# A change to a kernel

A Trainium2 kernel in raw Bass. Each change is traced through the code before it is run; then its result is given, and at the end why.

## The inputs

From the reference program:

~~~python
D_MODEL = 1024
BATCH = 1
SEQ = 1024
DEPTH = 2
HEAD_DIM = 64
ROPE_THETA = 10000.0
RMS_EPS = 1e-6
MIX_HALF = D_MODEL // 2
A_HEADS = MIX_HALF // HEAD_DIM
A_KV_HEADS = 2
IDX_HEADS = 8
IDX_DIM = 64
DSA_TOPK = 256
Q_BLOCK = 128
B_HEAD_DIM = 128
B_HEADS = MIX_HALF // B_HEAD_DIM
B_CHUNK = 64
C_WIDTH = MIX_HALF
C_BLOCKS = 8
C_BLOCK_W = C_WIDTH // C_BLOCKS
CONV_WIDTH = 4
RG_C = 8.0
D_HEADS = MIX_HALF // HEAD_DIM
D_KV_HEADS = 2
WINDOW = 128
MLP_HIDDEN = 4 * D_MODEL
N_EVEN = (DEPTH + 1) // 2
N_ODD = DEPTH // 2
EVEN_SPLITS = (A_HEADS * HEAD_DIM, A_KV_HEADS * HEAD_DIM, A_KV_HEADS * HEAD_DIM,
               IDX_HEADS * IDX_DIM, IDX_DIM, IDX_HEADS,
               MIX_HALF, MIX_HALF, MIX_HALF, MIX_HALF)
ODD_SPLITS = (C_WIDTH, C_WIDTH, D_HEADS * HEAD_DIM, D_KV_HEADS * HEAD_DIM, D_KV_HEADS * HEAD_DIM)
kernel_name = 'hybrid_dsa_hgrn2_rglru_swa_trunk'
~~~

The reference program's inputs, by name, type and shape:

~~~text
x: float32 [1, 1024, 1024]
positions: int32 [1, 1024]
norm_mix_g: float32 [2, 1024]
norm_mlp_g: float32 [2, 1024]
even_w_in: float32 [1, 1024, 3400]
even_w_out: float32 [1, 1024, 1024]
a_q_norm_g: float32 [1, 64]
a_k_norm_g: float32 [1, 64]
b_lb_logits: float32 [2, 512]
b_out_norm_g: float32 [1, 128]
odd_w_in: float32 [1, 1024, 1792]
odd_w_out: float32 [1, 1024, 1024]
c_conv_w: float32 [1, 4, 512]
c_conv_b: float32 [1, 512]
c_rgate_w: float32 [1, 8, 64, 64]
c_rgate_b: float32 [1, 512]
c_igate_w: float32 [1, 8, 64, 64]
c_igate_b: float32 [1, 512]
c_lambda: float32 [1, 512]
d_q_norm_g: float32 [1, 64]
d_k_norm_g: float32 [1, 64]
d_sinks: float32 [1, 8]
mlp_w_up: float32 [2, 1024, 4096]
mlp_w_down: float32 [2, 4096, 1024]
~~~

## The kernel

This version passes the check below. Parts that the changes do not touch are left out, as marked.

~~~python
from contextlib import ExitStack
import math
import numpy as np
import concourse.bass as bass
from concourse import mybir
ALU = mybir.AluOpType
ACT = mybir.ActivationFunctionType
AX_X = mybir.AxisListType.X
F32 = mybir.dt.float32
F32R = mybir.dt.float32r
BF16 = mybir.dt.bfloat16
F16 = mybir.dt.float16
# ... lines 13 to 16 left out
P = 128
S = 1024
D = 1024
T = S // P
KC = D // P
HT = S // 2
HID = 4 * D
HD = 64
# ... lines 25 to 31 left out
MLP_UNITS, MLP_SUMS = S_UNITS * S_ITERS + 8, S_SUMS * S_ITERS + 16
# ... lines 33 to 35 left out
C_G, C_X, D_Q, D_K, D_V = 0, 512, 1024, 1536, 1664
# ... lines 37 to 49 left out
    def link(self, instruction):
        self.wait(self.mark(instruction))
def build(nc, a, inv_freq, out):
    with ExitStack() as ctx:
        base = (nc.sbuf_base + 31) // 32 * 32
        KB = 1024
        def at(name, off, shape, dt=F32):
            return nc.alloc_sbuf_tensor_at(name, shape, dt, offset=base + off)
        def sem(name):
            return ctx.enter_context(nc.semaphore(name))
        R_H, R_WH, R_WL, R_RAW, R_X, R_U, R_C = 0, 64 * KB, 96 * KB, 128 * KB, 136 * KB, 168 * KB, 200 * KB
        M1, M2 = R_WH + 16 * KB, R_WL + 16 * KB
# ... lines 62 to 79 left out
        def const(name, cols, dt=F32, size=4):
# ... lines 81 to 84 left out
        ident, head_ones, rot = const("ident", 128), const("head_ones", 128), const("rot", 128)
        lmask = at("lmask", co[0], [P, 7, P], I8)
        cbias = const("cbias", 256)
# ... lines 88 to 90 left out
        epsc, onec = const("epsc", 1), const("onec", 1)
# ... lines 92 to 106 left out
        SCOFF = [0, 128]
# ... lines 108 to 115 left out
        def small(name, cols, dt=F32):
# ... lines 117 to 156 left out
        chosen = {q: at(f"chosen{q}", R_X + 4 * SCOFF[q - 1], [P, (q + 1) * P], BF16) for q in range(2, T)}
        RING = 4
        cl = at("cl", R_U, [P, RING, 512])
        acc = at("acc", R_U + 8 * KB, [P, 2, 512])
        klT = at("klT", R_U + 12 * KB, [P, 512])
        St = at("St", R_U + 14 * KB, [P, 512])
        ek = at("ek", R_C, [P, 512])
        qe = at("qe", R_C + 2 * KB, [P, 512])
        oc = at("oc", R_X, [P, 4, S])
        dqT = at("dqT", R_U + 16 * KB, [P, 4, S])
        aa, th, ii0, rc = (at(n, R_X + (16 + 4 * i) * KB, [P, S]) for i, n in enumerate(("aa", "th", "ii0", "rc")))
        xc0, xc1, rr, ii1 = (at(n, R_U + 4 * i * KB, [P, S]) for i, n in enumerate(("xc0", "xc1", "rr", "ii1")))
# ... lines 169 to 181 stand in the diff
        diag1 = at("diag1", R_C, [P, 3, 512], BF16)
        identb1 = at("identb1", R_C + 3 * KB, [P, P + 2], BF16)
        nearb1 = at("nearb1", R_C + 3 * KB + 512, [P, 2 * P], BF16)
        gw = at("gw", R_C, [P, 8, P])
        ub = at("ub", R_C, [P, 2, HT])
        ps = ctx.enter_context(nc.psum_tensor("ps", [P, 8, 512], F32))
        signs = at("signs", R_X, [P, 1024], I8)
        scr_v = nc.dram_tensor("scr_v", (P, T, 512), F32, kind="Internal").ap()
        scr_g = nc.dram_tensor("scr_g", (P, 4, S), F32, kind="Internal").ap()
        scr_x = nc.dram_tensor("scr_x", (P, T, D), F32, kind="Internal").ap()
        scr_cs = nc.dram_tensor("scr_cs", (P, 2, S), F32, kind="Internal").ap()
        w0 = a["even_w_in"][0].rearrange("(k p) c -> p k c", p=P)
        w1 = a["odd_w_in"][0].rearrange("(k p) c -> p k c", p=P)
        def halves(ap, dt, which):
            return ap.bitcast(dt)[:, which::2]
        def cols(w, c):
            return [(slice(0, P), w[:, :, c:c + P])]
        def head_pair(w, c):
            return [(slice(0, HD), w[:, :, c:c + HD]), (slice(HD, P), w[:, :, c + 4 * HD:c + 5 * HD])]
        MIX0 = [("iq", j, cols(w0, I_Q + j * P)) for j in range(4)]
        MIX0 += [("ik", 0, cols(w0, I_K))]
        MIX0 += [("aq", j, head_pair(w0, A_Q + j * HD)) for j in range(4)]
        MIX0 += [("ak", 0, cols(w0, A_K)), ("av", 0, cols(w0, A_V))]
        MIX0 += [(n, j, cols(w0, c + j * P)) for n, c in (("bq", B_Q), ("bf", B_F), ("bi", B_I), ("bg", B_G))
                 for j in range(4)]
# ... lines 207 to 214 stand in the diff
        U_MLP0 = U_OUT0 + N_OUT
        U_MIX1 = U_MLP0 + MLP_UNITS
        U_OUT1 = U_MIX1 + len(MIX1)
# ... lines 218 to 277 left out
        att = {n: sem(n) for n in (
            "k_hi", "k_lo", "v_hi", "v_lo", "blanks", "q_turned", "q_scaled", "q_hi", "q_lo",
            "mx_done", "mx_read", "m_ready", "diag_ready", "st_done", "p_hi", "p_lo", "pv_done",
            "o_copied", "o_norm", "o_hi", "o_lo")}
# ... lines 282 to 284 left out
        q_copied = [[sem(f"q_copied{l}_{i}") for i in range(n)] for l, n in enumerate((2, 3))]
# ... lines 286 to 292 left out
        N_VALUES = 2 * (1 + 4 + 1)
# ... lines 294 to 325 left out
        H_MLP1 = H_MIX1 + 2 * len(MIX1)
# ... lines 327 to 329 left out
        ROPE0 = [(k, j, hf) for k, j, _ in MIX0 if k in ("iq", "ik", "aq", "ak") for hf in range(2)]
        ROPE1 = [(k, j, hf) for k, j, _ in MIX1 if k in ("dq", "dk") for hf in range(2)]
# ... lines 332 to 378 left out
        TILES = [[(q, g, kb) for q in range(T) for g in range(2) for kb in key_blocks(l, q)] for l in range(2)]
# ... lines 380 to 382 left out
        LAG, N_QUERY_BUFS = 2, (2, 3)
# ... lines 384 to 390 left out
        EARLIER = [dict.fromkeys(att, 0), dict.fromkeys(att, 2 * T)]
        EARLIER[1].update(k_hi=2, k_lo=2, v_hi=1, v_lo=1, blanks=1)
# ... lines 393 to 419 left out
        def query_cols(q):
            return slice(q * P, (q + 1) * P)
        def half(g):
            return slice(g * HD, g * HD + HD)
# ... lines 424 to 426 left out
        def by_head(ap):
            return ap.rearrange("p (h c) -> p h c", h=4)
        def block_outputs(layer, q, g=None):
# ... lines 430 to 440 left out
        def _(sp):
            def load_unit(n, pieces):
                if n >= 2:
                    sp.wait_ge(w_ready, n - 1)
                dst = w_raw[:, n % 2, :].rearrange("p (k c) -> p k c", k=KC)
# ... lines 446 to 465 left out
            for r, n in ((R_AQ, "a_q_norm_g"), (R_AK, "a_k_norm_g"), (R_DQ, "d_q_norm_g"), (R_DK, "d_k_norm_g")):
                sp.dma_start(crow[r:r + 1, :].rearrange("p (t c) -> p t c", t=2),
                             a[n].unsqueeze(1).to_broadcast((1, 2, HD))).then_inc(const_landed, 16)
            sp.dma_start(posi[:], a["positions"].to_broadcast((P, S))).then_inc(const_landed, 16)
            sp.dma_start(invf[:], inv_freq).then_inc(const_landed, 16)
            sp.dma_start(sinkb[:], a["d_sinks"].to_broadcast((P, 8))).then_inc(const_landed, 16)
# ... lines 472 to 478 left out
            def load_out(first, w, units):
                for j in units:
# ... lines 481 to 485 left out
                    for g in range(2):
                        r = j // 4 * 512 + g * 4 * HD + j % 4 * HD
                        sp.dma_start(w_raw[half(g), n % 2, :], w[0, r:r + HD, :]).then_inc(raw_landed[n % 2], 16)
            def load_mlp(first, layer):
                up = a["mlp_w_up"][layer].rearrange("(k p) c -> p k c", p=P)
                dn = a["mlp_w_down"][layer].rearrange("(k p) c -> p k c", p=P)
                sp.wait_ge(w_ready, first)
                def group(i, begins=False):
                    for r, j in enumerate((1, 2, 3, 0)):
                        sp.wait_ge(w_ready, S_UNITS * i + (first + r - 3))
                        if begins and r == 2:
                            if layer:
                                sp.wait_ge(att["st_done"], len(TILES[0]) + len(TILES[1]))
                            else:
                                sp.wait_ge(down_done, mlp_base(layer)[1])
                        sp.dma_start(raws[r].rearrange("p (k c) -> p k c", k=KC), up[:, :, bass.ds((4 * i + j) * P, P)]) \
                            .then_inc(raw_landed[r], 16)
                    for r, (k, c) in enumerate(((0, 0), (1, 0), (0, 1), (1, 1))):
                        sp.wait_ge(w_ready, S_UNITS * i + (first + r + 1))
                        sp.dma_start(raws[r].rearrange("p (k c) -> p k c", k=2),
                                     dn[:, bass.ds(4 * i + 2 * k, 2), c * HT:(c + 1) * HT]).then_inc(raw_landed[r], 16)
# ... lines 507 to 516 left out
            sp.wait_ge(att["pv_done"], len(TILES[0]))
# ... lines 518 to 527 left out
            for n, (_, _, pieces) in enumerate(MIX1):
                load_unit(U_MIX1 + n, pieces)
                if n == 2:
# ... lines 531 to 534 left out
                    for i, w in enumerate(("c_rgate_w", "c_igate_w")):
                        blocks = a[w][0].rearrange("(n two) c d -> two c n d", two=2)
                        for par in range(2):
                            rows_ = slice(par * HD, par * HD + HD)
                            sp.dma_start(gw[rows_, 4 * i:4 * i + 4, rows_], blocks[par]).then_inc(gw_landed, 16)
            load_out(U_OUT1, a["odd_w_out"], range(2))
# ... lines 541 to 546 stand in the diff
                    load_out(U_OUT1, a["odd_w_out"], range(2, 4))
                    sp.wait_ge(oc_lo, 4)
                sp.dma_start(x[:, t, :], scr_x[:, t, :]).then_inc(x_landed[t], 16)
# ... lines 550 to 556 left out
        def _(pool):
# ... lines 558 to 574 left out
            def split_low(n):
                k = slot_of(n)
                pool.wait_ge(w_hi_ready, n + 1)
                g.tensor_tensor(w_lo[:, k, :], w_raw[:, n % 2, :], w_hi[:, k, :].bitcast(F32),
                                ALU.subtract).then_inc(w_ready, 1)
# ... lines 580 to 582 left out
            def split_mlp(layer):
                h0, g0, n0, u0, _, s0 = mlp_base(layer)
# ... lines 585 to 669 left out
            def attention(layer, PF, PH, PL, diag):
                Z = EARLIER[layer]
# ... lines 672 to 694 left out
                for n in range(STEPS[layer]):
# ... lines 696 to 706 left out
                    if q is not None:
                        dst = block_outputs(layer, q)
# ... lines 709 to 715 left out
            def normed_low(d):
                dk = slice(d * P, (d + 1) * P)
# ... lines 718 to 777 left out
        def _(act):
            own = Count(act, own_act)
            s = nc.scalar
            def first_weights(layer, r):
                _, g0, n0, _, _, _ = mlp_base(layer)
# ... lines 783 to 816 left out
            act.wait_ge(consts_built, 1)
            norm(0)
            act.wait_ge(ct_turned, 1)
            s.activation(cT[:], ps[:, 7, 0:N_ROWS], ACT.Copy).then_inc(ct_ready, 1)
# ... lines 821 to 825 left out
            def rope_part(layer, kind, j, hf, p):
                r = rope_index(layer, kind, j, hf)
                act.wait_ge(proj_done, p + 1)
                if r >= 2:
                    act.wait_ge(rope_done, r - 1)
                src = ps[:, p % 4, :]
                gain = {"aq": R_AQ, "ak": R_AK, "dq": R_DQ, "dk": R_DK}.get(kind)
                if gain is None:
                    s.activation(xg[:, r % 2, :], src, ACT.Copy).then_inc(proj_free, 1)
                else:
                    q = sq_index(layer, kind, j, hf)
                    s.activation(xg[:, r % 2, :], src, ACT.Identity, scale=cT[:, gain:gain + 1])
                    if q >= 2:
# ... lines 839 to 854 stand in the diff
                Z, NQ, N = EARLIER[layer], N_QUERY_BUFS[layer], len(TILES[layer])
                def query_high(q):
                    act.wait_ge(att["q_scaled"], Z["q_scaled"] + q + 1)
                    if q >= NQ:
                        act.wait_ge(att["st_done"], Z["st_done"] + FIRST[layer][q - NQ + 1])
                    for g in range(2):
                        s.activation(by_head(QS[half(g), q % NQ, g, :]), Q[half(g), :, query_cols(q)], ACT.Copy) \
                            .then_inc(att["q_hi"], 1)
                def query_copy(q):
                    act.wait_ge(att["q_hi"], Z["q_hi"] + 2 * q + 2)
                    if q == 0:
                        for g in range(2):
                            s.activation(QS[half(1 - g), 0, g, :], QS[half(g), 0, g, :].bitcast(F32), ACT.Copy) \
                                .then_inc(q_copied[layer][0], 16)
                        return
                    for g in range(2):
                        act.dma_start(QS[half(1 - g), q % NQ, g, :].bitcast(F32), QS[half(g), q % NQ, g, :].bitcast(F32)) \
                            .then_inc(q_copied[layer][q % NQ], 16)
                def signs(q):
                    w = (q + 1) * P
                    blk = score[:, SCOFF[q]:SCOFF[q] + w]
                    s.activation(blk, blk, ACT.Copy, scale=sfl[:, q - 2:q - 1]).then_inc(signs_back, 1)
                def sink_exps(q):
                    for g in range(2):
# ... lines 879 to 897 stand in the diff
                if layer == 1:
                    sink_exps(0)
                for n in range(STEPS[layer]):
                    if n < N:
                        act.wait_ge(att["st_done"], Z["st_done"] + n + 1)
                        if n >= 3:
                            act.wait_ge(att["pv_done"], Z["pv_done"] + n - 2)
# ... lines 905 to 907 left out
                    if q is not None:
                        act.wait_ge(att["o_norm"], Z["o_norm"] + q + 1)
# ... lines 910 to 912 left out
                    if u is not None:
                        q, g = divmod(u, 2)
                        act.wait_ge(att["pv_done"], Z["pv_done"] + n - LAG + 1)
                        dst = block_outputs(layer, q, g)
                        s.activation(o_sum[dst], by_head(ps[half(g), 5 + g, :]), ACT.Copy)
                        s.activation(o_den[dst], by_head(ps[half(1 - g), 5 + g, :]), ACT.Copy).then_inc(att["o_copied"], 1)
# ... lines 919 to 927 left out
                    if layer == 1 and n < 4:
                        s.activation(h_hi[:, n, :], oc[:, n, :], ACT.Copy).then_inc(oc_hi, 1)
# ... lines 930 to 1008 left out
            p, nv = 0, 0
# ... lines 1010 to 1023 left out
            def count_masks(p):
                level = p - BIT_FIRST
                if 0 <= level < LEVELS:
                    act.wait_ge(level_ready, level + 1)
                    for i, q in enumerate(reversed(LONG)):
                        w = (q + 1) * P
                        if level <= HIGH_BITS:
                            keys = halves(score[:, SCOFF[q]:SCOFF[q] + w], I16, 1)
                        else:
                            keys = low_keys[q][:]
# ... lines 1034 to 1199 left out
            def gates(j):
                act.wait_ge(gate_done, j + 1)
                if j == 0:
                    act.wait_ge(x_saved, 16 * T)
                s.activation(rr[:], ps[:, 4:6, :].rearrange("p b c -> p (b c)"), ACT.Sigmoid,
                             bias=cT[:, R_RB + j:R_RB + j + 1]).then_inc(gate_read, 1)
                s.activation(ii[j % 2][:], ps[:, 6:8, :].rearrange("p b c -> p (b c)"), ACT.Sigmoid,
                             bias=cT[:, R_IB + j:R_IB + j + 1]).then_inc(gate_read, 1)
                act.wait_ge(gate_read, 2 * j + 1)
                if j:
                    act.wait_ge(oc_ready, j)
                s.activation(aa[:], rr[:], ACT.Exp, scale=sp_neg[:, j:j + 1]).then_inc(a_ready, 1)
                s.activation(th[:], rr[:], ACT.Tanh, scale=sp_pos[:, j:j + 1]).then_inc(a_ready, 1)
            def root(j):
                act.wait_ge(frac_ready, j + 1)
                s.activation(th[:], th[:], ACT.Sqrt).then_inc(root_ready, 1)
            p = H_MIX1
            for m, hf in HALVES1:
                kind, j, _ = MIX1[m]
                src = ps[:, p % 4, :]
                if kind == "cg":
                    act.wait_ge(proj_done, p + 1)
                    if j >= 2:
                        act.wait_ge(oc_ready, j - 1)
                    s.activation(gel[:, j % 2, hf * HT:(hf + 1) * HT], src, ACT.Gelu_apprx_tanh).then_inc(proj_free, 1)
                    if hf == 1 and j >= 1:
                        root(j - 1)
                elif kind == "cx":
                    act.wait_ge(proj_done, p + 1)
                    if j >= 2:
                        act.wait_ge(conv_done, j - 1)
                    s.activation(xpad[j % 2][:, 3 + hf * HT:3 + (hf + 1) * HT], src, ACT.Copy).then_inc(proj_free, 1)
# ... lines 1232 to 1257 stand in the diff
        @block.vector
        def _(dve):
            own = Count(dve, own_dve)
            v = nc.vector
            def norm_tile(phase, t):
                bufs = XN[phase]
                buf = bufs[t % len(bufs)]
# ... lines 1265 to 1271 left out
                else:
                    v.tensor_scalar(buf[:], x[:, t, :], rstd[:, t:t + 1], None, ALU.mult).then_inc(n_xn, 1)
            def norm_low(phase, t):
                for b in range(2):
                    dve.wait_ge(n_hi, 16 * phase + 2 * t + b + 1)
                    if phase == 0:
                        dst = slice(t * P, (t + 1) * P)
                        v.tensor_tensor(h_lo[:, 4 * b:4 * b + 4, dst],
                                        ps[:, turned_bank(phase, t, b), :].rearrange("p (k c) -> p k c", k=4),
                                        h_hi[:, 4 * b:4 * b + 4, dst].bitcast(F32), ALU.subtract).then_inc(n_lo, 1)
                        continue
                    for k in range(4):
                        kc = 4 * b + k
                        dst = slice(t * P, (t + 1) * P)
# ... lines 1286 to 1290 left out
            def add_bank(g, t, hf, bank0=4):
                dve.wait_ge(down_done, g + 1)
                dst = x[:, t, hf * HT:(hf + 1) * HT]
                v.tensor_tensor(dst, ps[:, bank0 + g % 4, :], dst, ALU.add).then_inc(x_added, 1)
# ... lines 1295 to 1349 left out
            def rotate(layer, kind, j, hf):
# ... lines 1351 to 1359 left out
                if kind in ("ak", "dk"):
# ... lines 1361 to 1363 left out
                    dst = (kT if layer == 0 else dkT)[:, tk]
                    v.tensor_tensor(dst, t2[:, b, :], key_rms[layer][:], ALU.mult).then_inc(rope_done, 1)
                else:
                    dst = {"iq": iqT, "aq": qT, "dq": dqT}[kind][:, j, tk] if kind != "ik" else ikT[:, tk]
# ... lines 1368 to 1374 left out
            def index_query_low(q):
                part = slice(q * P, (q + 1) * P)
                dve.wait_ge(iq_hi, 2 * (q - 1))
                for par in range(2):
                    half = slice(par * HD, par * HD + HD)
# ... lines 1380 to 1382 left out
            def add_scores(n):
                q, bk, h = SC_ITEMS[n]
                w = min(512, (q + 1) * P - bk * 512)
                dst = score[:, SCOFF[q] + bk * 512:SCOFF[q] + bk * 512 + w]
# ... lines 1387 to 1515 left out
            def choose_keys(q, part):
# ... lines 1517 to 1524 left out
                if part == 1:
                    link(v.tensor_tensor_scan(pref[:, 0:w], onec[:].to_broadcast((P, w)), eq, 0.0, ALU.mult, ALU.add))
# ... lines 1527 to 1529 left out
                if part == 3:
                    link(v.scalar_tensor_tensor(out=blk, in0=blk, scalar=thr[:, i:i + 1], in1=eq,
                                                op0=ALU.is_gt, op1=ALU.add))
# ... lines 1533 to 1546 stand in the diff
                    return nearb[:, 2 * P - w:2 * P]
                def maximum(c):
                    q, g, h, b = MAXES[layer][c]
                    w = min(512, len(key_blocks(layer, q)) * P - b * 512)
# ... lines 1551 to 1553 left out
                    if h == 0 and b == 0 and u >= 4:
                        dve.wait_ge(att["diag_ready"], Z["diag_ready"] + u - 3)
                    dve.wait_ge(att["mx_done"], Z["mx_done"] + c + 1)
# ... lines 1557 to 1563 left out
                    dve.wait_ge(att["mx_read"], Z["mx_read"] + c + 1)
# ... lines 1565 to 1570 left out
                    v.tensor_tensor(arg, sinks, near, ALU.subtract).then_inc(sink_arg, 1)
# ... lines 1572 to 1581 left out
                def normalise(q):
                    dst = block_outputs(layer, q)
                    if layer == 1:
                        dve.wait_ge(z_spread, q + 1)
                        v.tensor_tensor(o_den[dst], o_sum[dst], by_head(ps[:, 7, :]), ALU.mult).then_inc(att["o_norm"], 1)
                        return
                    dve.wait_ge(att["o_copied"], Z["o_copied"] + 2 * q + 2)
                    own.link(v.reciprocal(o_den[dst], o_den[dst]))
                    v.tensor_tensor(o_den[dst], o_sum[dst], o_den[dst], ALU.mult).then_inc(att["o_norm"], 1)
                def oc_low(j):
                    dve.wait_ge(oc_hi, j + 1)
                    v.tensor_tensor(h_lo[:, j, :], oc[:, j, :], h_hi[:, j, :].bitcast(F32), ALU.subtract).then_inc(oc_lo, 1)
                def add_oc_sum(i):
                    t, hf = OC_TILES[i // 2], i % 2
                    dve.wait_ge(x_landed[t], 48)
# ... lines 1597 to 1627 stand in the diff
                    for c in maxes_at(layer, n):
                        maximum(c)
                    if layer == 1 and n == 0:
                        scale_queries(layer, Q, 6)
                        scale_queries(layer, Q, 7)
# ... lines 1633 to 1635 left out
                    if u is not None and u % 2 and layer == 1:
# ... lines 1637 to 1640 left out
                    if u is not None and u % 2 and layer == 1:
                        normalise(u // 2)
                    if n >= N:
                        continue
# ... lines 1645 to 1651 stand in the diff
                        for part in range(4):
                            if part * m // 4 == i and q + 2 < T:
                                choose_keys(q + 2, part)
            attention(0, qT, QS0, QL0, kT, KS0, va, VH0, VL0, identb0, nearb0)
            dve.wait_ge(b_ready, 8)
            dve.wait_ge(att["st_done"], len(TILES[0]))
# ... lines 1658 to 1740 left out
            def mlp_by_halves(layer):
                h0, g0, n0, u0, q0, _ = mlp_base(layer)
# ... lines 1743 to 1750 left out
                with dve.Fori(0, S_ITERS) as i:
# ... lines 1752 to 1767 left out
                    for k in range(7):
                        for t in (0, 2):
                            e = 4 * k + t
                            dve.wait_ge(down_done, S_SUMS * i + (g0 + e + 2))
                            for c in S_TARGETS[k]:
                                dst = shared[:, t:t + 2, :] if c is None else                                     x[:, 4 * (1 - c[0]) + t:4 * (1 - c[0]) + t + 2, c[1] * HT:(c[1] + 1) * HT]
# ... lines 1774 to 1779 left out
                for rows, fs in ((slice(4, 8), 1), (slice(0, 4), 0), (slice(0, 4), 1)):
                    dst = x[:, rows, fs * HT:(fs + 1) * HT]
                    own.link(v.tensor_tensor(dst, dst, shared[:], ALU.add))
            def mlp_last(layer):
                u1, q1 = mlp_base(layer)[3] + 7 * S_ITERS, mlp_base(layer)[4] + 4 * S_ITERS
                for p in range(2 * MLP_GROUP):
# ... lines 1786 to 1790 left out
                    dst = slice(hf * HT, (hf + 1) * HT)
# ... lines 1792 to 1799 left out
            def conv(j):
                w = [cT[:, R_CONVW + 4 * k + j:R_CONVW + 4 * k + j + 1] for k in range(4)]
                src, dst = xpad[j % 2], xc[j % 2]
# ... lines 1803 to 1820 left out
            def recur_b(j):
# ... lines 1822 to 1825 left out
                v.tensor_tensor(oc[:, j, :], rc[:], gel[:, j % 2, :], ALU.mult).then_inc(oc_ready, 1)
            conv(0)
            for j in range(3):
                conv(j + 1)
                recur_a(j)
# ... lines 1831 to 1847 stand in the diff
            mlp_last(1)
            for t in range(T):
                for hf in range(2):
                    add_bank(G_MLP1 + S_SUMS * S_ITERS + 2 * t + hf, t, hf)
        @block.tensor
        def _(pe):
            t_ = nc.tensor
            def turn(phase, t):
                bufs = XN[phase]
                buf = bufs[t % len(bufs)]
# ... lines 1858 to 1878 left out
            def project_unit_half(p, n, hf, between=None):
                if hf == 0:
                    pe.wait_ge(w_ready, n + 1)
                if p >= 4:
                    pe.wait_ge(proj_free, p - 3)
                project(p, slot_of(n), hf, between)
# ... lines 1885 to 1923 left out
            def mlp_by_halves(layer):
                h0, g0, n0, u0, _, _ = mlp_base(layer)
# ... lines 1926 to 1966 left out
            def down_last(layer, turns=None):
                _, g0, n0, u0, _, _ = mlp_base(layer)
# ... lines 1969 to 1977 left out
            def rope_products(layer, kind, j, hf, p):
# ... lines 1979 to 1982 left out
                if r == len(ROPE0):
                    pe.wait_ge(gate_read, 8)
                t_.matmul(ps[:, 4, :], rot[:], xg[:, r % 2, :], start=True, stop=True).then_inc(rot_done, 1)
                if kind in ("aq", "dq"):
                    q = sq_index(layer, kind, j, hf)
# ... lines 1988 to 1993 stand in the diff
                                        head_ones[:, 0:P:HD], start=True, stop=True)
                    ins.then_inc(sq_used, 1)
                if kind in ("ak", "dk"):
# ... lines 1997 to 2004 stand in the diff
                        pe.wait_ge(iw_ready, 1)
                    for t in range(4):
                        ins = t_.transpose(ps[:, 6, t * P:(t + 1) * P], xg[:, r % 2, t * P:(t + 1) * P], ident[:])
                    ins.then_inc(iw_turned, 1)
# ... lines 2009 to 2015 stand in the diff
                    ins = t_.transpose(ps[:, 5, t * P:(t + 1) * P], buf[:, t * P:(t + 1) * P], ident[:])
                ins.then_inc(v_turned, 1)
            def turn_spread_scales(layer, q):
                pe.wait_ge(rq_spread, T * layer + q + 1)
                if layer == 0:
                    bank = 4
                    if q:
                        pe.wait_ge(att["q_scaled"], q)
                    else:
                        pe.wait_ge(rot_read, len(ROPE0))
                else:
                    bank = (7, 4)[q % 2]
                    if q >= 2:
                        pe.wait_ge(att["q_scaled"], T + q - 1)
                    else:
                        pe.wait_ge(rot_read, len(ROPE0) + len(ROPE1))
                for j in range(4):
                    ins = t_.transpose(ps[:, bank, j * P:(j + 1) * P], rqb[layer][:, q % 2, j * P:(j + 1) * P], ident[:])
                ins.then_inc(att["q_turned"], 1)
            def attention(layer, QS, QL, KS, VH, VL, PH, PL, diag, identb, nearb):
                Z, NQ, N = EARLIER[layer], N_QUERY_BUFS[layer], len(TILES[layer])
                VHc, VLc = (t.rearrange("p t b c -> p (t b c)") for t in (VH, VL))
                def maximum(c):
                    q, g, h, b = MAXES[layer][c]
                    kb = key_blocks(layer, q)
# ... lines 2041 to 2043 left out
                    pe.wait_ge(att["q_hi"], Z["q_hi"] + 2 * q + 2)
                    pe.wait_ge(q_copied[layer][q % NQ], 32 * (q // NQ + 1))
                    if q == 0:
                        pe.wait_ge(att["k_lo"], Z["k_lo"] + g + 1)
                    if c >= len(banks):
                        pe.wait_ge(att["mx_read"], Z["mx_read"] + c - len(banks) + 1)
                    t_.matmul(ps[:, banks[c % len(banks)], 0:w], QS[:, q % NQ, g, h * P:(h + 1) * P], KS[:, g, k0:k0 + w],
                              start=True, stop=True).then_inc(att["mx_done"], 1)
                def logits(n):
                    q, g, kb = TILES[layer][n]
                    u, keys, out_ = 2 * q + g, slice(kb * P, (kb + 1) * P), ps[:, 2 + n % 2, :]
                    if n == FIRST[layer][q]:
                        pe.wait_ge(q_copied[layer][q % NQ], 32 * (q // NQ + 1))
                        pe.wait_ge(att["q_lo"], Z["q_lo"] + q + 1)
                    if n >= 2:
                        pe.wait_ge(att["p_hi"], Z["p_hi"] + n - 1)
# ... lines 2060 to 2065 left out
                    else:
                        bias = nearb[:, 0:P] if layer else None
                    if bias is not None:
                        t_.matmul(out_, bias, identb[:, 0:P].unsqueeze(1).to_broadcast((P, 4, P)), start=False, stop=False)
                    pe.wait_ge(att["diag_ready"], Z["diag_ready"] + u + 1)
                    t_.matmul(out_, identb[:, P:P + 1].to_broadcast((P, P)), diag[:, u % 3, :], start=False, stop=True) \
                        .then_inc(att["st_done"], 1)
                def outputs(n):
                    q, g, kb = TILES[layer][n]
                    u = 2 * q + g
                    kbs = key_blocks(layer, q)
# ... lines 2077 to 2082 stand in the diff
                    out_, cs = ps[:, 5 + g, :], slice((3 * kb + g) * HD, (3 * kb + g + 2) * HD)
                    products(out_, (VHc[:, cs], VLc[:, cs]), (PH[:, n % 3, :], PL[n % 3][:]), kb == kbs[0], kb == kbs[-1])                         .then_inc(att["pv_done"], 1)
                def turn_sums(q):
                    pe.wait_ge(att["o_copied"], Z["o_copied"] + 2 * q + 2)
                    if q:
                        pe.wait_ge(att["o_norm"], Z["o_norm"] + q)
                    for h in range(4):
                        ins = t_.matmul(sums_of_block(q)[:, 2 * h:2 * h + 2], o_den[:, 4 + h, query_cols(q)],
                                        ident[:, 0:P:HD], start=True, stop=True)
# ... lines 2092 to 2139 left out
            nv = 0
            pending = None
            def follow(layer, kind, j, hf, p):
                nonlocal nv
                if kind in ("iq", "ik", "aq", "ak", "dq", "dk"):
                    rope_products(layer, kind, j, hf, p)
                elif kind in ("av", "dv"):
                    turn_values(nv, p, (vtmp, vtmp1)[layer], len(ROPE0) + layer * len(ROPE1))
                    nv += 1
                elif kind == "bi":
                    turn_values(nv, p, tmpB[:, 0, :], len(ROPE0))
                    nv += 1
            p = 0
            for n, (kind, j, _) in enumerate(MIX0):
                for hf in range(2):
# ... lines 2155 to 2174 left out
                    pending = (kind, j, hf, p)
# ... lines 2176 to 2197 left out
            for n in range(HG_SLOTS):
                c, l = divmod(n, 7)
                if c < T:
                    tk = slice(c * P, (c + 1) * P)
                    for i in ([8 * c] if l == 0 else []) + [8 * c + l + 1]:
# ... lines 2203 to 2208 left out
                        for h in range(4):
                            hs = slice(h * P, (h + 1) * P)
                            keys, queries = (cl[:, n % RING, hs],) * 2 if i % 8 else (kf[:, c, hs], qf[:, c, hs])
# ... lines 2212 to 2262 left out
            pending = None
            def gate_products(j):
# ... lines 2265 to 2270 left out
                for i in range(2):
                    for hf in range(2):
                        ins = t_.matmul(ps[:, 4 + 2 * i + hf, :], gw[:, 4 * i + j, :], xc[j % 2][:, hf * HT:(hf + 1) * HT],
# ... lines 2274 to 2276 left out
            for n, hf in HALVES1:
                kind, j, _ = MIX1[n]
                if (n, hf) == (0, 0):
                    pe.wait_ge(n_lo, 32 + 10)
                elif n == 1 and hf == 0:
                    turn(2, T - 2)
# ... lines 2283 to 2305 stand in the diff
            mlp_by_halves(1)
            up_last(1)
            down_last(1)
# ... lines 2309 to 2327 left out
~~~

## The check

Each version is built for the chip and then run in the instruction-level simulator with its race detector on. The run must end, and the outputs must be finite and agree with the reference within bounds. A version can fail by a data race, a semaphore race, a deadlock, NaN or inf, wrong values, a read of memory that it has not written, or a refusal by the build. The simulator fills memory that was never written with NaN and refuses most reads of bytes that still belong to an earlier tile. The race detector takes semaphore waits and drains, with what follows from them, as order. Queue order serves between TensorE's matmuls and transposes, except in the row-tile case below; on another engine it does not order a compute instruction's write after an earlier compute instruction's read, whatever the distance. It also counts as data races, when nothing orders them, two engines on one PSUM bank and 32-partition quadrant, reads included; two matmuls from different row tiles of one tiling mode into one bank and quadrant; and two Pool instructions in which different Q7 cores both read or both write the same 16 partitions, the cores being counted from each operand's start partition. A wait on an engine's compute instruction covers its earlier compute instructions. Most reads of SBUF or PSUM bytes last written under another tensor's name are refused, padding included.

## Change 1, to the kernel above

~~~diff
--- before.py
+++ after.py
@@ -169,13 +169,13 @@
         ii, xc = [ii0, ii1], [xc0, xc1]
         gel = at("gel", M1 + 8 * KB, [P, 2, S])
         dkT = at("dkT", M2 + 12 * KB, [P, S])
-        dv = at("dv", M1 + 12 * KB, [P, T, P])
+        dv = at("dv", R_X + 24 * KB, [P, T, P])
         xpad = [at(f"xpad{i}", M2 + 4128 * i, [P, S + 8]) for i in range(2)]
-        vtmp1 = at("vtmp1", M1 + 8 * KB, [P, HT])
-        KS1 = at("KS1", M1, [P, 2, S], F32R)
+        vtmp1 = at("vtmp1", R_X + 20 * KB, [P, HT])
+        KS1 = at("KS1", M1 + 8 * KB, [P, 2, S], F32R)
         QS1 = at("QS1", M2, [P, 3, 2, 512], F32R)
-        PH1 = at("PH1", M1 + 8 * KB, [P, 3, 512], F32R)
-        PF1, PL1 = ([at(f"{n}1_{i}", o, [P, 512], dt) for i, o in enumerate((R_U + 12 * KB, R_U + 14 * KB, M1 + 14 * KB))]
+        PH1 = at("PH1", M1, [P, 3, 512], F32R)
+        PF1, PL1 = ([at(f"{n}1_{i}", o, [P, 512], dt) for i, o in enumerate((R_U + 12 * KB, R_U + 14 * KB, M1 + 6 * KB))]
                     for n, dt in (("PF", F32), ("PL", F32R)))
         QL1 = at("QL1", R_U + 16 * KB, [P, 4, S], F32R)
         VH1, VL1 = (at(n, R_U + o * KB, [P, T, 3, HD], F32R) for n, o in (("VH1", 0), ("VL1", 6)))
@@ -207,8 +207,9 @@
         MIX1 = []
         for j in range(4):
             MIX1 += [("cx", j, cols(w1, C_X + j * P)), ("cg", j, cols(w1, C_G + j * P))]
+        MIX1 += [("dk", 0, cols(w1, D_K))]
         MIX1 += [("dq", j, head_pair(w1, D_Q + j * HD)) for j in range(4)]
-        MIX1 += [("dk", 0, cols(w1, D_K)), ("dv", 0, cols(w1, D_V))]
+        MIX1 += [("dv", 0, cols(w1, D_V))]
         HALVES1 = [(0, 0), (1, 0), (0, 1), (1, 1)] + [(n, hf) for n in range(2, len(MIX1)) for hf in range(2)]
         N_OUT = KC
         U_OUT0 = len(MIX0)
@@ -541,6 +542,15 @@
             sp.wait_ge(x_saved, 16 * T)
             sp.wait_ge(oc_ready, 4)
             for t in OC_TILES:
+                if t == 5:
+                    sp.wait_ge(v_turned, N_VALUES)
+                if t == 6:
+                    for q in (1, 2):
+                        sp.wait_ge(att["q_hi"], EARLIER[1]["q_hi"] + 2 * q + 2)
+                        for g in range(2):
+                            sp.dma_start(QS1[half(1 - g), q, g, :].bitcast(F32), QS1[half(g), q, g, :].bitcast(F32)) \
+                                .then_inc(q_copied[1][q], 16)
+                    sp.wait_ge(att["v_lo"], EARLIER[1]["v_lo"] + 2)
                 if t == 7:
                     sp.wait_ge(att["q_turned"], 2 * T)
                 if t == 0:
@@ -839,16 +849,20 @@
                         act.wait_ge(sq_used, q - 1)
                     s.activation(sq[:, q % 2, :], src, ACT.Square).then_inc(proj_free, 1)
             def key_root(layer, hf):
-                act.wait_ge(sq_used, 10 * layer + 9 + hf)
+                act.wait_ge(sq_used, (9, 11)[layer] + hf)
                 if hf:
                     act.wait_ge(rope_done, rope_index(layer, "ak" if layer == 0 else "dk", 0, 0) + 1)
                 s.activation(key_rms[layer][:], ps[:, 5, :], ACT.Sqrt, scale=1.0 / HD, bias=epsc[:]).then_inc(sdk_ready, 1)
             def query_root(layer):
-                act.wait_ge(sq_used, 10 * layer + 8)
+                act.wait_ge(sq_used, (8, 20)[layer])
                 s.activation(rq[:], ps[:, 5, 0:64], ACT.Sqrt, scale=1.0 / HD, bias=epsc[:]).then_inc(sdq_ready, 1)
-            def values_part(i, dst, p, buf):
+            def values_begun(p, buf):
                 act.wait_ge(proj_done, p + 1)
                 s.activation(buf, ps[:, p % 4, :], ACT.Copy).then_inc(proj_free, 1)
+            def values_part(i, dst, p, buf):
+                values_begun(p, buf)
+                values_turned(i, dst)
+            def values_turned(i, dst):
                 act.wait_ge(v_turned, i + 1)
                 s.activation(dst, ps[:, 5, :].rearrange("p (t c) -> p t c", t=4), ACT.Copy).then_inc(v_ready, 1)
             def attention(layer, Q, QS, K, KS, V, VH, PF, PH):
@@ -879,19 +893,30 @@
                         act.wait_ge(sink_arg, 2 * q + g + 1)
                         c = 8 * (q % 3) + 4 * g
                         s.activation(es[:, c:c + 4], es[:, c:c + 4], ACT.Exp).then_inc(sink_exp, 1)
+                def values_high(keys):
+                    s.activation(VH[:, keys, 0:3:2, :], V[:, keys, :].rearrange("p t (g c) -> p t g c", g=2), ACT.Copy) \
+                        .then_inc(att["v_hi"], 1)
                 query_high(0)
-                s.activation(KS[half(0), 0, :], K[half(0), :], ACT.Copy).then_inc(att["k_hi"], 1)
-                query_copy(0)
-                s.activation(KS[half(1), 1, :], K[half(1), :], ACT.Copy).then_inc(att["k_hi"], 1)
                 if layer == 0:
+                    s.activation(KS[half(0), 0, :], K[half(0), :], ACT.Copy).then_inc(att["k_hi"], 1)
+                    query_copy(0)
+                    s.activation(KS[half(1), 1, :], K[half(1), :], ACT.Copy).then_inc(att["k_hi"], 1)
                     act.wait_ge(sg_saved[0], 64)
                     act.wait_ge(sg_saved[1], 64)
                     act.wait_ge(vb_saved, 16 * 8)
-                act.wait_ge(att["k_lo"], Z["k_lo"] + 2)
-                s.activation(VH[:, :, 0:3:2, :], V.rearrange("p t (g c) -> p t g c", g=2), ACT.Copy).then_inc(att["v_hi"], 1)
-                for q in range(1, NQ):
-                    query_high(q)
-                    query_copy(q)
+                    act.wait_ge(att["k_lo"], Z["k_lo"] + 2)
+                    values_high(slice(0, T))
+                    for q in range(1, NQ):
+                        query_high(q)
+                        query_copy(q)
+                else:
+                    query_copy(0)
+                    for q in range(1, NQ):
+                        query_high(q)
+                    values_turned(N_VALUES - 2, dv[:, 0:4, :])
+                    values_high(slice(0, 4))
+                    values_part(N_VALUES - 1, dv[:, 4:8, :], H_MLP1 - 1, vtmp1[:])
+                    values_high(slice(4, 8))
                 if layer == 0:
                     act.wait_ge(thr_ready, 1)
                     signs(2)
@@ -1232,26 +1257,31 @@
                     if hf == 1 and j >= 1:
                         gates(j - 1)
                 elif kind == "dv":
-                    act.wait_ge(oc_ready, 4)
-                    values_part(nv, dv[:, 4 * hf:4 * hf + 4, :], p, vtmp1[:])
-                    nv += 1
+                    if hf == 0:
+                        query_root(1)
+                        values_begun(p, vtmp1[:])
                 else:
-                    if kind == "dq" and j == 0 and hf == 0:
+                    if kind == "dk" and hf == 0:
                         act.wait_ge(conv_done, 4)
                     rope_part(1, kind, j, hf, p)
-                    if kind == "dq" and j == 0 and hf == 0:
-                        gates(3)
-                    if kind == "dq" and j == 1 and hf == 1:
-                        root(3)
                     if kind == "dk":
                         if hf == 0:
-                            query_root(1)
-                        key_root(1, hf)
+                            gates(3)
+                        else:
+                            key_root(1, 0)
+                    if kind == "dq" and j == 0 and hf == 0:
+                        key_root(1, 1)
+                    if kind == "dq" and j == 0 and hf == 1:
+                        root(3)
+                    if kind == "dq" and j == 1 and hf == 1:
+                        act.wait_ge(oc_ready, 4)
+                        act.wait_ge(rope_done, len(ROPE0) + 2)
+                        for g in range(2):
+                            s.activation(KS1[half(g), g, :], dkT[half(g), :], ACT.Copy).then_inc(att["k_hi"], 1)
                 p += 1
                 n = U_MIX1 + (p - H_MIX1) // 2 + 3
                 if p % 2 == 0 and n < U_OUT1:
                     round_weights(n)
-            act.wait_ge(rope_done, len(ROPE0) + len(ROPE1))
             attention(1, dqT, QS1, dkT, KS1, dv, VH1, PF1, PH1)
             norm(3)
             mlp(1)
@@ -1533,14 +1563,27 @@
                     link(v.tensor_scalar(chosen[q][:], blk, BIG, -BIG, ALU.mult, ALU.add))
                     diag = chosen[q][:, q * P:(q + 1) * P]
                     v.tensor_tensor(diag, diag, nearb0[:, P:2 * P], ALU.add).then_inc(keys_chosen, 1)
+            def query_low(layer, Q, QS, QL, q):
+                dve.wait_ge(att["q_hi"], EARLIER[layer]["q_hi"] + 2 * q + 2)
+                for g in range(2):
+                    ins = v.tensor_tensor(QL[half(g), :, query_cols(q)], Q[half(g), :, query_cols(q)],
+                                          by_head(QS[half(g), q % N_QUERY_BUFS[layer], g, :]).bitcast(F32), ALU.subtract)
+                ins.then_inc(att["q_lo"], 1)
+            def keys_low(K, KS, Z, gs):
+                for g in gs:
+                    dve.wait_ge(att["k_hi"], Z["k_hi"] + g + 1)
+                    v.tensor_tensor(KS[half(1 - g), g, :], K[half(g), :], KS[half(g), g, :].bitcast(F32), ALU.subtract) \
+                        .then_inc(att["k_lo"], 1)
+            def constants(layer, identb, nearb):
+                own.link(v.tensor_copy(identb[:, 0:P], ident[:]))
+                own.link(v.memset(identb[:, P:P + 2], -1.0))
+                if layer == 0:
+                    own.link(v.memset(nearb[:, 0:P], 0.0))
+                    own.link(v.tensor_copy(nearb[:, P:2 * P], cbias[:, P:2 * P]))
+                else:
+                    own.link(v.tensor_copy(nearb[:], cbias[:]))
             def attention(layer, Q, QS, QL, K, KS, V, VH, VL, identb, nearb):
                 Z, NQ, N = EARLIER[layer], N_QUERY_BUFS[layer], len(TILES[layer])
-                def query_low(q):
-                    dve.wait_ge(att["q_hi"], Z["q_hi"] + 2 * q + 2)
-                    for g in range(2):
-                        ins = v.tensor_tensor(QL[half(g), :, query_cols(q)], Q[half(g), :, query_cols(q)],
-                                              by_head(QS[half(g), q % NQ, g, :]).bitcast(F32), ALU.subtract)
-                    ins.then_inc(att["q_lo"], 1)
                 def bias_of(q, b, w):
                     if layer == 0 and q >= 2:
                         return chosen[q][:, b * 512:b * 512 + w]
@@ -1597,31 +1640,34 @@
                     dve.wait_ge(down_done, G_OUT1 + i + 1)
                     part = x[:, t, hf * HT:(hf + 1) * HT]
                     v.tensor_tensor(part, ps[:, 4, :], part, ALU.add).then_inc(x_added, 1)
-                for g in range(2):
-                    dve.wait_ge(att["k_hi"], Z["k_hi"] + g + 1)
-                    v.tensor_tensor(KS[half(1 - g), g, :], K[half(g), :], KS[half(g), g, :].bitcast(F32), ALU.subtract) \
-                        .then_inc(att["k_lo"], 1)
-                    if g == 0:
-                        query_low(0)
-                own.link(v.tensor_copy(identb[:, 0:P], ident[:]))
-                own.link(v.memset(identb[:, P:P + 2], -1.0))
+                def values_low(keys, i):
+                    dve.wait_ge(att["v_hi"], Z["v_hi"] + i + 1)
+                    return v.tensor_tensor(VL[:, keys, 0:3:2, :], V[:, keys, :].rearrange("p t (g c) -> p t g c", g=2),
+                                           VH[:, keys, 0:3:2, :].bitcast(F32), ALU.subtract)
                 if layer == 0:
-                    own.link(v.memset(nearb[:, 0:P], 0.0))
-                    own.link(v.tensor_copy(nearb[:, P:2 * P], cbias[:, P:2 * P]))
+                    keys_low(K, KS, Z, range(1))
+                    query_low(layer, Q, QS, QL, 0)
+                    keys_low(K, KS, Z, range(1, 2))
+                    constants(layer, identb, nearb)
                 else:
-                    own.link(v.tensor_copy(nearb[:], cbias[:]))
+                    own.link(v.memset(VL[:, :, 1, :].bitcast(F32), 0.0))
+                    v.tensor_copy(VH[:, :, 1, :], onec[:].unsqueeze(2).to_broadcast((P, T, HD))).then_inc(att["blanks"], 1)
+                    query_low(layer, Q, QS, QL, 1)
                 for c in range(first_max(layer, 1)):
                     maximum(c)
-                dve.wait_ge(att["v_hi"], Z["v_hi"] + 1)
-                v.tensor_copy(VH[:, :, 1, :], onec[:].unsqueeze(2).to_broadcast((P, T, HD))).then_inc(att["blanks"], 1)
-                own.link(v.tensor_tensor(VL[:, :, 0:3:2, :], V.rearrange("p t (g c) -> p t g c", g=2),
-                                         VH[:, :, 0:3:2, :].bitcast(F32), ALU.subtract))
-                v.memset(VL[:, :, 1, :].bitcast(F32), 0.0).then_inc(att["v_lo"], 1)
-                if layer == 1:
+                if layer == 0:
+                    dve.wait_ge(att["v_hi"], Z["v_hi"] + 1)
+                    v.tensor_copy(VH[:, :, 1, :], onec[:].unsqueeze(2).to_broadcast((P, T, HD))).then_inc(att["blanks"], 1)
+                    own.link(values_low(slice(0, T), 0))
+                    v.memset(VL[:, :, 1, :].bitcast(F32), 0.0).then_inc(att["v_lo"], 1)
+                    for q in range(1, NQ):
+                        query_low(layer, Q, QS, QL, q)
+                else:
+                    values_low(slice(0, 4), 0).then_inc(att["v_lo"], 1)
                     scale_queries(layer, Q, 4)
                     scale_queries(layer, Q, 5)
-                for q in range(1, NQ):
-                    query_low(q)
+                    query_low(layer, Q, QS, QL, 2)
+                    values_low(slice(4, 8), 1).then_inc(att["v_lo"], 1)
                 for n in range(STEPS[layer]):
                     if layer == 1 and oc_sum(n - 1) is not None:
                         add_oc_sum(oc_sum(n - 1))
@@ -1645,7 +1691,7 @@
                     q = block_begun(layer, n)
                     if q is not None:
                         if q >= 1 and q + NQ - 1 < T:
-                            query_low(q + NQ - 1)
+                            query_low(layer, Q, QS, QL, q + NQ - 1)
                     q = TILES[layer][n][0]
                     if layer == 0:
                         m, i = FIRST[0][q + 1] - FIRST[0][q], n - FIRST[0][q]
@@ -1831,17 +1877,23 @@
                 recur_b(j)
             dve.wait_ge(cs_landed, 32)
             for i, (kind, j, hf) in enumerate(ROPE1):
-                if kind == "dk" and hf == 0:
+                if i + 1 == len(ROPE1):
                     query_scale(1)
                 rotate(1, kind, j, hf)
                 if i == 1:
                     recur_a(3)
                 if i == 2:
                     recur_b(3)
+                if i == 6:
+                    keys_low(dkT, KS1, EARLIER[1], range(2))
+                if i == 7:
+                    dve.wait_ge(consts_built, 2)
+                    constants(1, identb1, nearb1)
             dve.wait_ge(rope_done, len(ROPE0) + len(ROPE1))
             for q in range(4):
                 scale_queries(1, dqT, q)
-            dve.wait_ge(consts_built, 2)
+                if q == 0:
+                    query_low(1, dqT, QS1, QL1, 0)
             attention(1, dqT, QS1, QL1, dkT, KS1, dv, VH1, VL1, identb1, nearb1)
             add_and_norm(3, G_OUT1 + 16)
             mlp_by_halves(1)
@@ -1988,6 +2040,8 @@
                     if j == 0 and hf == 0:
                         if layer == 0:
                             pe.wait_ge(iw_ready, 2)
+                        else:
+                            pe.wait_ge(sdk_ready, 4)
                     for t in range(4):
                         c = 8 * (4 * hf + t) + 2 * j
                         ins = t_.matmul(ps[:, 5, c:c + 2], sq[:, q % 2, t * P:(t + 1) * P],
@@ -1997,8 +2051,8 @@
                     q = sq_index(layer, kind, j, hf)
                     if hf:
                         pe.wait_ge(sdk_ready, 2 * layer + 1)
-                    else:
-                        pe.wait_ge(sdq_ready, layer + 1)
+                    elif layer == 0:
+                        pe.wait_ge(sdq_ready, 1)
                     t_.matmul(ps[:, 5, :], head_ones[:], sq[:, q % 2, :], start=True, stop=True).then_inc(sq_used, 1)
                 if kind == "ik":
                     if hf:
@@ -2009,7 +2063,10 @@
             def turn_values(i, p, buf, n_rope):
                 pe.wait_ge(proj_free, p + 1)
                 pe.wait_ge(rot_read, n_rope)
-                pe.wait_ge(sdk_ready, 2 if n_rope == len(ROPE0) else 4)
+                if n_rope == len(ROPE0):
+                    pe.wait_ge(sdk_ready, 2)
+                else:
+                    pe.wait_ge(sdq_ready, 2)
                 if i:
                     pe.wait_ge(v_ready, i)
                 for t in range(4):
@@ -2077,6 +2134,8 @@
                     if n == 0:
                         pe.wait_ge(att["v_lo"], Z["v_lo"] + 1)
                         pe.wait_ge(att["blanks"], Z["blanks"] + 1)
+                    if layer == 1 and kb == 4 and kb > kbs[0]:
+                        pe.wait_ge(att["v_lo"], Z["v_lo"] + 2)
                     if kb == kbs[0] and u >= 2:
                         pe.wait_ge(att["o_copied"], Z["o_copied"] + u - 1)
                     pe.wait_ge(att["p_lo"], Z["p_lo"] + n + 1)
@@ -2283,23 +2342,28 @@
                     turn(2, T - 1)
                 elif n == 0:
                     pe.wait_ge(n_lo, 48)
-                project_unit_half(p, U_MIX1 + n, hf)
-                if pending is not None:
-                    follow(1, *pending)
+                if kind == "dv":
+                    last = pending
+                    def among(k):
+                        if k == 3:
+                            follow(1, *last)
+                        if k == 5 and hf == 1:
+                            turn_spread_scales(1, 0)
+                            turn_spread_scales(1, 1)
+                    project_unit_half(p, U_MIX1 + n, hf, among)
+                else:
+                    project_unit_half(p, U_MIX1 + n, hf)
+                    if pending is not None:
+                        follow(1, *pending)
                 pending = (kind, j, hf, p)
                 p += 1
                 if hf == 1 and kind == "cx" and j >= 1:
                     gate_products(j - 1)
-                if hf == 0 and kind == "dq" and j == 0:
+                if hf == 0 and kind == "dk":
                     gate_products(3)
-                if kind == "dv":
-                    turn_spread_scales(1, 2 * hf)
-                    turn_spread_scales(1, 2 * hf + 1)
+            turn_spread_scales(1, 2)
+            turn_spread_scales(1, 3)
             follow(1, *pending)
-            pe.wait_ge(v_ready, nv)
-            pe.wait_ge(sdq_ready, 2)
-            pe.wait_ge(sdk_ready, 4)
-            pe.wait_ge(rope_done, len(ROPE0) + len(ROPE1))
             pe.wait_ge(proj_free, H_MLP1)
             attention(1, QS1, QL1, KS1, VH1, VL1, PH1, PL1, diag1, identb1, nearb1)
             out_projection_of_attention(3, U_OUT1, G_OUT1 + OC_SUMS)
~~~

### Trace

1. Hunks in order.
 - `dv` moves to R_X+24K, `vtmp1` to R_X+20K; `KS1` to M1+8K, `PH1` to M1, the third PF/PL buffer to M1+6K.
 - `MIX1`: `dk` goes before the `dq` units.
 - SP: waits at t==5 and t==6, four QS1 DMAs on `q_copied[1][1..2]`.
 - ACT: `key_root`/`query_root` counts, `values_begun`/`values_turned`, split `values_high`, early `KS1` high halves, new places for `gates(3)`, `root(3)` and the roots.
 - DVE: `query_low`, `keys_low` and `constants` lifted out; V lows in two halves; new slots in the ROPE1 loop.
 - PE: bank 5 waits change, `v_lo` waits split, `among` interleaves in the `dv` projections, tail waits removed.

2. Addresses. The T×D fp32 residual takes 32 KiB, matching R_X..R_U, so tile t is taken to sit at R_X+4t K. `oc` covers tiles 0–3, `aa` 4, `th` 5, `ii0` 6, `rc` 7. `vtmp1` (2 KiB) lies in `th`; `dv` (8·128·4 = 4 KiB) fills `ii0`. `KS1` (8 KiB) lies exactly on `gel`; `PH1` is 6 KiB and PL's third buffer ends at M1+8K. The new layout has no overlap among these.

3. Does ACT overwrite `th`, `ii0` or `gel` while recurrences still read them? ACT executes `act.wait_ge(oc_ready, 4)` at dq j=1 hf=1, before its KS1 writes and before `values_begun`. `oc_ready` 4 is raised by the last instruction of `recur_b(3)`, which reads `gel`; `th` and `ii0` are consumed ahead of it. `x_saved` was waited on in `gates(0)`. Closed.

4. Can that wait hang? DVE runs `recur_b(3)` after rotate i=2 (dq0 hf0). It needs `root(3)`, issued by ACT at dq0 hf1, which needs `recur_a(3)` after rotate i=1 (dk hf1). Rotate 1 needs `key_root(1,1)`, issued at dq0 hf0 and waiting for `sq_used` 12 and rotate 0. PE issues the dk hf1 products after projecting dq0 hf0. `rope_part` of dq1 hf1 needs rotate 3, after `recur_b(3)`; `root(3)` stands earlier in ACT's queue. No cycle.

5. Square counts: layer 0 gives 8 aq + 2 ak = 10. With dk first, 11 and 12 are keys and 13–20 queries; `(9, 11)[layer] + hf` and `(8, 20)[layer]` match. Bank 5: dk hf1 waits `sdk_ready` 3, dq0 hf0 waits `sdk_ready` 4, `turn_values` waits `sdq_ready` 2. Each reader has finished. `sq_index` is left out; its following the new order is not shown.

6. Banks 4–7 of the gates: `gate_products(3)` follows the dk hf0 projection. The first layer-1 rotation has r == len(ROPE0), now dk hf0, issued after dk hf1's projection with `gate_read` 8. `gates(3)` follows `rope_part` of dk hf0, which needs no PE product. Closed.

7. `dv` on PE. In dv hf0, `among(3)` issues dq3 hf1's products, so `sq_used` reaches 20; ACT's `query_root(1)` then passes and `values_begun` frees the bank. In dv hf1, `among(3)` turns the first values: `proj_free`, all `rot_read`, `sdq_ready` 2. DVE does `query_scale(1)` then rotate 9, both fed by earlier work. `among(5)` turns scales into banks 7 and 4 after every `rot_read`. Projection accumulates in banks 0–3, so the interleave meets no open group.

8. Tail of PE: scales 2 and 3 wait `q_scaled` T+1 and T+2. DVE scales 0, waits q_hi 16+2 for `query_low(0)`, then scales on. ACT gives `query_high(0)` as soon as `q_scaled` is T+1. ACT then does queries 1 and 2, `values_turned(10)` (v_turned 11), `values_part(11)`. PE's last `turn_values` waits v_ready 11 and the last `proj_free`. Every link advances, and N_VALUES = 12 agrees.

9. The removed `pe.wait_ge(v_ready, nv)`: can `outputs(0)` write bank 5 while ACT reads the final values? `v_lo` Z+1 covers only the first half. However `p_lo` rests on `p_hi`, an ACT result queued after `values_part`, and a wait on an ACT instruction covers earlier ones. Closed. `proj_free` H_MLP1 protects banks 0–3.

10. V halves: Z is 1 for `v_hi`, `v_lo`, `blanks`. `values_low(0:4)` waits 2, the second waits 3. With a 128 window, block q=4 takes keys 3 and 4, so kb=4 > kbs[0]=3 triggers `v_lo` Z+2 at the first use of the second half. Earlier q use keys ≤3. The VL memset and VH ones precede the first `v_lo` on DVE. Closed.

11. Early keys: `keys_low` at i=6 waits `k_hi` 3 and 4; ACT had waited for both dk rotations and for `oc_ready` 4, so dkT is complete and `gel` is dead. `constants` at i=7 writes R_C+3K over `gw`; DVE's `recur_a(3)` needs ACT's gates, hence `gate_done` 4. `ub` shares those bytes with `gw`, but its users are left out.

12. Queries: `QL1` and `dqT` share R_U+16K. `query_high(q)` reads dqT first, and `query_low(q)` waits for both halves before subtracting in place. Only that block's columns change, and q_lo rises in order 0, 1, 2.

13. SP: `q_copied[1][1]` receives 16+16 = 32, as PE waits. Block 4's ACT copies follow `st_done`, which follows PE's wait, so increments do not mix. `query_high(4)` is likewise behind `logits` that waited `q_lo`. Per the Trainium skill's DMA page, only the full count means all data has landed; both DMAs are fully counted.

14. Can SP's position starve maximum(q=1)? It needs SP to reach tile 6; tile 7 waits for all q_turned. Tile 5 waits v_turned 12, tile 6 waits q_hi and v_lo 3; none needs the q=1 maximum, as DVE does only q=0 maxima before the last V low. OC_TILES is left out; an ascending 4,5,6,7 start works, and no printed line contradicts it.

15. Tile reloads: tile 5 follows PE's last read of `vtmp1`; tile 6 follows both DVE reads of `dv`, with ACT's read implied by `v_hi`. Ordered.

16. Weighing: no printed line yields a failure. The riskiest new access is `KS1` over `gel`, closed by `act.wait_ge(oc_ready, 4)`; the residual doubt is OC_TILES order and hidden aliases such as `key_rms`. The forecast is a pass.

Verdict before the run: it passes the check (chance of passing: 75 in 100).

### Result

The version failed with a data race.

~~~text
RaceCondition: Single-core race (core 0)
READ(dv_180) without proper synchronization with prior op WRITE(dv_180) which is Activation instruction #1224, but this READ is only synchronized with Activation instructions through #1217.
Prior Instruction I-4132 : ACT Activation wait:S[v_turned]>=11 out=[dt.float32@dv_180_set:[[1024, 128], [1, 512]]] in=[dt.float32@ps_set+2560:[[4096, 128], [1, 512]], 0, 1, 0] func=ActivationFunctionType.Copy  update:S[v_ready]++1
Current Instruction I-4133 : ACT Activation out=[dt.float32r@VH1_194_set:[[1536, 128], [192, 4], [128, 2], [1, 64]]] in=[dt.float32@dv_180_set:[[1024, 128], [1, 512]], 0, 1, 0] func=ActivationFunctionType.Copy  update:S[v_hi]++1
~~~

## Trying a fix

The message names two ACT instructions. The prior one, I-4132, is the copy in `values_turned(N_VALUES - 2, ...)`: it waits `v_turned` 11, writes `dv` keys 0 to 3 and raises `v_ready`. The current one, I-4133, is the copy in `values_high(slice(0, 4))`, which reads those bytes into `VH1`. It carries no wait; ACT is synchronized with itself only through #1217, while the writer is #1224. Queue order does not order this read after the write. The change set it off by placing `values_high` directly behind `values_turned` and using the `k_lo` wait only in layer 0. `values_high(slice(4, 8))` has the same slip behind `values_part(N_VALUES - 1, ...)`. A repair needs ACT to wait for its own `v_ready`: `values_turned(i)` brings it to i + 1, so 11 and 12. Waits at the two layer 1 calls leave layer 0 untouched.

~~~diff
--- before.py
+++ after.py
@@ -915,6 +915,8 @@
                         query_high(q)
                     values_turned(N_VALUES - 2, dv[:, 0:4, :])
+                    act.wait_ge(v_ready, N_VALUES - 1)
                     values_high(slice(0, 4))
                     values_part(N_VALUES - 1, dv[:, 4:8, :], H_MLP1 - 1, vtmp1[:])
+                    act.wait_ge(v_ready, N_VALUES)
                     values_high(slice(4, 8))
                 if layer == 0:
~~~

Each new wait stands between the `dv` write and its read, and counts exactly the increments made by then, 11 and 12. Both waits rest on ACT instructions already queued in front of them, so they add no deadlock, and later increments follow the first wait. The remaining risk is a second fault that the first one hid: the unshown order of `OC_TILES`, the maxima's banks, or `constants` writing over `gw` and `ub` earlier than before. A pass is more likely than not. Chance of passing: 77 in 100.

The patched version failed with a data race.

~~~text
RaceCondition: Single-core race (core 0)
WRITE(w_raw2_57) without proper synchronization with prior op READ(PH1_186) which is Pool instruction #531, but this WRITE is only synchronized with Pool instructions through #530. The current op is SDMA packets on HWDGE queue of SP (qSPDynamicHW) engines 0,1,2,3,4,5,6,7,8,9,10,11,12,13,14,15 (#214 on engine 0).
Prior Instruction I-1700 :  PL TensorTensor wait:S[p_hi]>=102 out=[dt.float32r@PL1_2_192_set:[[512, 128], [1, 512]]] in=[dt.float32@PF1_2_189_set:[[512, 128], [1, 512]], dt.float32@PH1_186_set+1024:[[1536, 128], [1, 512]]] op=AluOpType.subtract  update:S[p_lo]++1
[cut]
~~~

### A second try, on top of the first

The first fault is gone: the run now stops at another race that it hid. An SP DMA writes `w_raw2` over the third `PH1` buffer (element offset 1024) while Pool instruction #531 still reads it; SP is covered only through #530. The message is cut. Block q takes q + 1 key blocks in layer 0 and at most two in layer 1, so two groups give 72 and 30 tiles: `p_hi` 102 marks the last tile. In `load_mlp`, SP waits only for `st_done` 102, the last logits. That sufficed while `KS1` lay at M1; the change put `PH1` and a `PL1` buffer there. Their last use is by `outputs`. `pv_done` 102 follows `p_lo` 102, hence Pool, and covers PE's earlier logits. The wait at r == 2 also precedes the r == 3 load, likely a neighbour.

~~~diff
--- before.py
+++ after.py
@@ -497,5 +497,5 @@
                         if begins and r == 2:
                             if layer:
-                                sp.wait_ge(att["st_done"], len(TILES[0]) + len(TILES[1]))
+                                sp.wait_ge(att["pv_done"], len(TILES[0]) + len(TILES[1]))
                             else:
                                 sp.wait_ge(down_done, mlp_base(layer)[1])
~~~

The load into `raws[2]` then follows every read of `PH1` and of the buffer at M1+6K, and still follows the last logits on PE. The final outputs need only work that ACT, DVE, Pool and PE carry on without this load, so no cycle is seen. The count is 72 + 30 = 102. What remains is a user of M1 in left-out lines, such as a norm or weight buffer, with a wait fitted to the old layout. Chance of passing: 80 in 100.

The patched version passed the check.

The pass confirms the two `v_ready` waits and the `pv_done` wait together, not on a chip; no run tested the second `v_ready` wait alone. The patch cures both faults and keeps the change's moves. "SP waits only for `st_done` 102" is false: `sp.wait_ge(w_ready, S_UNITS * i + (first + r - 3))` stands too. `raws[3]` as a neighbour rests on left-out lines. So do the counts 72 and 30, since `key_blocks` is not printed; `p_hi` 102 in the message agrees with their sum.

## Why change 1 failed

The check decides both faults. On ACT, queue order does not order a read after an earlier write; a wait or drain must. Before the change, `act.wait_ge(att["k_lo"], Z["k_lo"] + 2)` stood before the V copy. ACT issued the key copies after the `dv` writes, and DVE raised `k_lo` after waiting for their `k_hi`, so that wait covered the writes.

For the second, a DMA may overwrite a buffer that another engine's compute instructions read only behind a wait that follows the last of those reads. The last `st_done` comes before the last tile's reads of `PH1`; the last `pv_done` comes after them.

Chip harm from the first fault is unclear. The Trainium skill's VectorE page measures stale same-engine reads on VectorE, and for a ScalarE accumulator result used as `scale`. Those measurements are not of one ScalarE copy reading another's 512-column output.

The trace in hindsight. Step 8 reached the place and passed over it: "ACT then does queries 1 and 2, `values_turned(10)` (v_turned 11), `values_part(11)`." It checked that each wait would be met and left out the `values_high` calls that read what those two write. Step 10, "V halves", then followed `v_hi` and `v_lo` and closed. Neither looked for a wait between ACT's write of `dv` and ACT's read of it.

Step 2 compared the moved buffers only with each other, the residual tiles, `oc`, `aa`, `th`, `ii0`, `rc` and `gel`. It did not follow `PH1` at M1 to the next writer there, the MLP load with its wait for `st_done`. The address of `raws` is not printed, but `load_mlp` shows a layer 1 wait that ends at the logits. That wait was worth testing against every buffer moved to a new place; the first try's run showed the race.

Step 16 therefore ranked `KS1` over `gel` as the riskiest access wrongly, and its "no printed line yields a failure" is false. The waits and counts recomputed in steps 5 and 8 hold.

To carry over. When a change moves a producer next to its consumer on one engine other than TensorE, or confines a wait to one layer, trace whether that wait also ordered the engine's own earlier write before its read, even when the wait names another engine's semaphore. When buffers trade places, test the wait of each later writer against the last read and the last write of the buffer that now lies there.
